# A change to a kernel

A Trainium2 kernel in Tile. Each change is traced through the code before it is run; then its result is given, and at the end why.

## The inputs

From the reference program:

~~~python
D_MODEL = 1024
BATCH = 1
SEQ = 512
DEPTH = 2
GRID_W = 64
EPS = 1e-6
A_HEADS = 8
A_KV_HEADS = 2
A_HEAD_DIM = 64
A_GROUP = A_HEADS // A_KV_HEADS
A_BLOCK = 128
ROPE_THETA = 10000.0
ROPE_FREQS = A_HEAD_DIM // 4
DN_HEADS = 8
DN_DK = 64
DN_DV = 64
DN_CONV_W = 5
DN_CHUNK = 64
D_FF = 2816
FFN_CONV_W = 3
N_BRANCH = 2
A_Q = A_HEADS * A_HEAD_DIM
A_KV = A_KV_HEADS * A_HEAD_DIM
DN_QK = DN_HEADS * DN_DK
DN_V = DN_HEADS * DN_DV
SPLIT_SIZES = (A_Q, A_KV, A_KV, DN_QK, DN_QK, DN_V, 2 * DN_HEADS, 2 * DN_HEADS, DN_V, N_BRANCH * D_MODEL)
N_IN = A_Q + 2 * A_KV + 2 * DN_QK + 2 * DN_V + 4 * DN_HEADS + N_BRANCH * D_MODEL
HEAD_DIM = 64
Q_BLOCK = 128
NSA_HEADS = 8
NSA_KV_GROUPS = 2
NSA_CMP_LEN = 32
NSA_CMP_STRIDE = 16
NSA_CMP_HIDDEN = 128
NSA_SEL_LEN = 64
NSA_SEL_TOPK = 16
NSA_WINDOW = 512
FORCE_SCORE = 1e9
NSA_WIDTH = NSA_HEADS * HEAD_DIM
NSA_KV_WIDTH = NSA_KV_GROUPS * HEAD_DIM
FOX_HEADS = 8
FOX_WIDTH = FOX_HEADS * HEAD_DIM
MEM_LEN = 256
MEM_HEADS = 4
def setup_inputs(seed=0):
    out = dict(first_inputs(seed))
    for name, value in second_inputs(seed + 1).items():
        if name != "x":
            out[name + "_2"] = value
    return out
def setup_inputs(seed=0):
    import zlib
    import numpy as np
    out = dict(_drawn_inputs(seed))
    spreads = {}
    factors = {'q_norm_g': 8.0,
     'k_norm_g': 8.0,
     'norm_g_2': 4.244,
     'mem_norm_g_2': 8.0,
     'nsa_q_norm_2': 8.0,
     'nsa_k_norm_2': 8.0,
     'cmp_pe_k_2': 8.0,
     'cmp_pe_v_2': 5.955,
     'fox_q_norm_2': 8.0,
     'fox_k_norm_2': 8.0,
     'mem_q_norm_2': 8.0,
     'mem_k_norm_2': 8.0}
    for name, (base, spread) in spreads.items():
        noise = np.random.default_rng([zlib.crc32(name.encode()), seed]).standard_normal(out[name].shape)
        drawn = base * np.exp(spread * noise) if base else spread * noise
        out[name] = jnp.asarray(drawn.astype(out[name].dtype))
    for name, factor in factors.items():
        out[name] = (out[name] * factor).astype(out[name].dtype)
    return out
~~~

## The kernel

This version passes the check below. Parts that the changes do not touch are left out, as marked.

~~~python
from collections import deque
import numpy as np
import concourse.bass as bass
from concourse import mybir
F32 = mybir.dt.float32
F32R = mybir.dt.float32r
BF16 = mybir.dt.bfloat16
I32 = mybir.dt.int32
AF = mybir.ActivationFunctionType
ALU = mybir.AluOpType
AX = mybir.AxisListType
PSUM = bass.MemoryType.PSUM
DRAM = bass.MemoryType.DRAM
LAG = [61, 156, 40]
QUEUE = mybir.DependencyInfo(mybir.DependencyClass.NoSync, mybir.DependencyReason.DATA)
# ... lines 16 to 23 left out
def _const_arrays():
# ... lines 25 to 30 left out
    c["blk2"] = (i[:, None] // 64 == np.arange(2)[None, :]) * 1.0
    c["neg"] = np.where(i[None, :] > i[:, None], NEG, 0.0)
    c["negf"] = np.where(i[:, None] % 64 <= i[None, :64], 0.0, NEG)
    c["negb"] = np.where(i[:, None] % 64 >= i[None, :64], 0.0, NEG)
    deca, decb = np.zeros((128, 128)), np.zeros((128, NT, 64))
    for b in range(4):
        for part in range(2):
            for half in range(2):
                deca[32 * b + 2 * half + part, 64 * half : 64 * half + 64] = 1.0
            for t in range(NT):
                decb[32 * b + 4 + 4 * part + t, t] = -1.0
    sel = np.zeros((128, 8))
    for h in range(8):
        sel[h, h] = sel[32 + h, h] = 1.0
    c["sel"] = sel
    c["deca"], c["decb"] = deca, decb.reshape(128, 256)
    c["uf"] = (same & le) * 1.0
    c["ub"] = (same & ge) * 1.0
    c["uall"] = same * 1.0
    c["utri"] = le * 1.0
    selp = np.zeros((128, 4, 128))
    for hh in range(4):
        for par in range(2):
            for base in (0, 32):
                selp[base + 2 * hh + par, hh, 64 * par : 64 * par + 64] = 1.0
    c["selp"] = selp.reshape(128, 512)
    t = np.arange(T)
    n = np.arange(32)
    ok = (n[None, :] < 31) & (n[None, :] * 16 + 31 <= t[:, None])
    c["cmpneg"] = np.where(ok, 0.0, NEG).reshape(NT, 128, 32).transpose(1, 0, 2).reshape(128, 128)
    c["cmpflag"] = (t >= 31).reshape(NT, 128).T * 1.0
    def tm(a):
        return a.reshape(NT, 128, 64).transpose(1, 0, 2).reshape(128, 256)
    f = np.float32
    inv = (f(10000.0) ** (-np.arange(16, dtype=f) / f(16))).astype(f)
    ang = np.stack([(t // 64).astype(f)[:, None] * inv, (t % 64).astype(f)[:, None] * inv], axis=1)
    co, si = np.cos(ang), np.sin(ang)
    c["c1"] = tm(np.stack([co, co], axis=2))
    c["s1"] = tm(np.stack([-si, si], axis=2))
    inv = (f(10000.0) ** (-np.arange(32, dtype=f) / f(32))).astype(f)
    ang = t.astype(f)[:, None] * inv
    co, si = np.cos(ang), np.sin(ang)
    c["c2"] = tm(np.concatenate([co, co], axis=1))
    c["s2"] = tm(np.concatenate([-si, si], axis=1))
    return {k: np.ascontiguousarray(v, dtype=np.float32) for k, v in c.items()}
_CONSTS = _const_arrays()
_COFF, _o = {}, 0
for _k, _v in _CONSTS.items():
    _COFF[_k] = (_o, _v.shape[1])
    _o += _v.shape[1]
def bc(ap, n):
    u = ap.unsqueeze(len(ap.shape))
    return u.to_broadcast(list(ap.shape) + [n])
def bch(ap, n, axis):
    u = ap.unsqueeze(axis)
    s = list(ap.shape)
    s.insert(axis, n)
    return u.to_broadcast(s)
class Net:
    def __init__(self, tc, I, consts, out):
        self.tc, self.nc, self.I, self.out = tc, tc.nc, I, out
        self.consts = consts
        nc = tc.nc
        self.V, self.G, self.S, self.PE = nc.vector, nc.gpsimd, nc.scalar, nc.tensor
        self.n = 0
        self._ctx = []
        self.bg, self.debt, self.after = [], 0.0, None
        self.aid, self.share = (0.0, 0.0), [0.0, 0.0]
        self.last, self.behind, self.begun, self.pin = deque(maxlen=LAG[0]), False, False, 0
    def pool(self, name, **kw):
        cm = self.tc.tile_pool(name=name, **kw)
        p = cm.__enter__()
        return p, cm
    def gpool(self, name, **kw):
        p, cm = self.pool(name, **kw)
        self._ctx.append(cm)
        return p
    def close(self):
        self.pgc.__exit__(None, None, None)
        for cm in reversed(self._ctx):
            cm.__exit__(None, None, None)
    def share_banks(self, on):
        self.flush()
        self.pgc.__exit__(None, None, None)
        self.pg, self.pgc = self.pool("pg", bufs=1 if on else 3, space=PSUM)
        self.ps = ((self.pg, "as"), (self.pg, "at")) if on else ((self.pa, "pa"), (self.pt, "pt"))
    def t(self, pool, shape, tag, dtype=F32, bufs=None):
        self.n += 1
        kw = {} if bufs is None else {"bufs": bufs}
        return pool.tile(list(shape), dtype, name=f"{tag}_{self.n}", tag=tag, **kw)
    def push(self, name, *gens):
        self.bg += [(name, g) for g in gens]
    def step(self):
        try:
            self.behind = self.begun = True
            return next(self.bg[0][1])
        except StopIteration:
            self.bg.pop(0)
            self.begun = False
            return 0.0
        finally:
            self.behind = False
    def pull(self, c):
        self.debt += c
        while self.bg and self.debt > 0:
            self.debt -= self.step()
        if not self.bg:
            self.debt = min(self.debt, 0.0)
    def need(self, name):
        while any(n == name for n, _ in self.bg):
            self.step()
    def lead(self, gens, amid=True):
        norm = self.g_end_norm()
        steps = [g for g, n in gens for _ in range(n)]
        at = [len(steps)] * 2
        if amid and steps:
            at = [8, 14]
        for i, g in enumerate(steps):
            if i in at:
                self.after = next(norm)
            next(g)
        for _ in norm:
            pass
        self.after = None
        self.led = [g for g, _ in gens]
    def follow(self):
        for g in self.led:
            self.run(g)
    def flush(self):
        if self.bg and self.begun:
            n = len(self.bg)
            while len(self.bg) == n:
                self.step()
        self.begun = False
    def run(self, gen, r=0.0, *also):
        w = self.weave((gen, 1.0), *also)
        while True:
            try:
                self.pull(next(w) * r)
            except StopIteration as e:
                return e.value if also else e.value[0]
    @staticmethod
    def weave(*streams):
        at = [0.0] * len(streams)
        out = [None] * len(streams)
        live = set(range(len(streams)))
        while live:
            k = min(live, key=lambda i: (at[i] / streams[i][1], i))
            try:
                c = next(streams[k][0])
                at[k] += c
                yield c
            except StopIteration as e:
                out[k] = e.value
                live.discard(k)
        return out
# ... lines 187 to 192 stand in the diff
        if not self.behind:
            self.last.append(ins.ins.name)
        elif self.last:
            self.tc.add_manual_dep(ins.ins, self.last[self.pin], QUEUE, reason="behind the foreground")
        return ins
    def tr(self, out, in_):
        k = in_.shape[0]
        return self.pe(self.PE.transpose(out, in_, self.ident[0:k, 0:k]))
    def tt(self, out, a, b, op, eng=None):
        return (eng or self.V).tensor_tensor(out, a, b, op)
    def stt(self, out, a, s, b, op0, op1):
        return self.V.scalar_tensor_tensor(out, a, s, b, op0, op1)
    def act(self, out, in_, f=AF.Copy, **kw):
        return self.S.activation(out, in_, f, **kw)
    def split(self, hi, lo, src, scale=None):
        if scale is None:
            self.act(hi, src)
            self.tt(lo, src, hi.bitcast(F32), ALU.subtract)
        else:
            self.act(hi, src, AF.Copy, scale=scale)
            self.stt(lo, src, scale, hi.bitcast(F32), ALU.mult, ALU.subtract)
    def rsqrt(self, y, v, post=1.0):
        shape = [v.shape[0], int(np.prod(v.shape[1:]))]
        V = self.V
        a = self.t(self.sm, shape, "nw")
        b = self.t(self.sm, shape, "nwb")
        V.tensor_scalar(a.bitcast(I32), v.bitcast(I32), 1, None, ALU.logical_shift_right)
        V.tensor_scalar(b.bitcast(I32), a.bitcast(I32), -1, 0x5F3759DF, ALU.mult, ALU.add)
        for it in range(3):
            self.tt(a, b, b, ALU.mult)
            self.stt(a, a, -0.5, v, ALU.mult, ALU.mult)
            last = it == 2
            self.stt(y if last and post == 1.0 else b, a, 1.5, b, ALU.add, ALU.mult)
        if post != 1.0:
            V.tensor_scalar(y, b, post, None, ALU.mult)
    def softplus(self, y, x, n):
        V = self.V
        p = x.shape[0]
        e = self.t(self.sm, [p, n], "spe", bufs=1)
        z = self.t(self.sm, [p, n], "spz", bufs=1)
        q = self.t(self.sm, [p, n], "spq", bufs=1)
        w = self.t(self.sm, [p, n], "spw", bufs=1)
        self.stt(e, x, -1.0, x, ALU.mult, ALU.max)
        self.act(e, e, AF.Exp, scale=-1.0)
        V.tensor_scalar(z, e, 2.0, None, ALU.add)
        V.reciprocal(w, z)
        self.tt(z, w, e, ALU.mult)
        self.tt(q, z, z, ALU.mult)
        V.tensor_scalar(w, q, 1.0 / 17, None, ALU.mult)
        for k in (15, 13, 11, 9, 7, 5, 3):
            self.stt(w, w, 1.0 / k, q, ALU.add, ALU.mult)
        self.stt(w, w, 1.0, z, ALU.add, ALU.mult)
        V.tensor_scalar(z, x, 0.0, None, ALU.max)
        self.stt(y, w, 2.0, z, ALU.mult, ALU.add)
    def const(self, pool, name, rows=128, cols=None, tag=None):
        o, w = _COFF[name]
        w = cols or w
        a = self.t(pool, [rows, w], tag or "c_" + name, bufs=None if tag else 1)
        self.nc.sync.dma_start(a, self.consts[0:rows, o : o + w])
        return a
    def setup(self):
        nc, I = self.nc, self.I
# ... lines 255 to 259 left out
        self.pa = self.gpool("pa", bufs=2, space=PSUM)
        self.pt = self.gpool("pt", bufs=2, space=PSUM)
# ... lines 262 to 284 left out
        for k, name in enumerate(("norm_mix_g", "norm_ffn_g", "norm_g_2", "mem_norm_g_2")):
# ... lines 286 to 309 left out
    def col_pieces(self, o, pieces):
        for r, nrow in pieces:
            ps = self.t(self.pt, [128, T], "pt")
            self.tr(ps[:, 0:nrow], r[0:nrow, :])
            self.V.tensor_copy(self.cols[:, o : o + nrow], ps[:, 0:nrow])
            o += nrow
    def row(self, pool, name, l, n, part=0, tag=None):
# ... lines 317 to 322 left out
    def wload(self, w, k0, nk, cols):
        nc_ = sum(n for _, n in cols)
        st = self.t(self.wp, [128, 512], "st", bufs=3)
        st, wh, wl = (
            a[:, 0 : nk * nc_].rearrange("p (k n) -> p k n", k=nk)
            for a in (st, self.t(self.wp, [128, 512], "wh", F32R), self.t(self.wp, [128, 512], "wl", F32R))
        )
# ... lines 330 to 337 left out
        eng = None
        if self.share[k] >= 1.0:
            self.share[k] -= 1.0
            eng = self.G
        self.tt(wl, st, wh.bitcast(F32), ALU.subtract, eng)
# ... lines 343 to 385 left out
    def g_tm32(self, w, cols, ps):
        wh, wl = self.wload(w, 0, NK, cols)
# ... lines 388 to 396 left out
        for t in range(NT):
            self.tr(ps[:, 32 * t : 32 * t + 32], d[:, 128 * t : 128 * t + 128])
# ... lines 399 to 401 left out
    def put_x(self, k, x, gcol, spill=True):
        if spill:
            self.nc.gpsimd.dma_start(self.xd[:, k, :], x)
        if gcol is None:
# ... lines 406 to 412 left out
        if self.s1 is None:
# ... lines 414 to 417 left out
    def g_end_norm(self):
        ps = self.t(self.pt, [128, T], "pt")
        for t in range(NT):
            last = self.mm(ps[:, t : t + 1], self.s1[:, 128 * t : 128 * t + 128], self.ones)
        yield last
# ... lines 423 to 429 left out
        for t in range(NT):
            last = self.mm(ps[:, 128 * t : 128 * t + 128], self.rt[:, t : t + 1].to_broadcast([128, 128]), self.ident)
        yield last
        self.R = self.t(self.xp, [128, T], "R")
        self.normed = self.act(self.R, ps).ins.name
# ... lines 435 to 437 left out
    def load_x(self, kind=0, lead=None):
        ld, xi = self.xin, self.xi
        self.begin_x()
        for k in range(NK):
            ps = self.t(self.pt, [128, T], "pt")
            for t in range(NT):
                last = self.tr(ps[:, 128 * t : 128 * t + 128], xi[:, t, 128 * k : 128 * k + 128])
# ... lines 445 to 447 left out
        self.after = last
        self.late()
        self.after = None
        self.lead(lead() if lead else [], False)
        self.xinc.__exit__(None, None, None)
    def residual(self, pool, w, K, hh, hl, scale, gcol, lead=None):
        old = self.xd
        self.begin_x()
        def evac(i, ps):
# ... lines 457 to 463 left out
            self.put_x(i, xn, gcol, spill=gcol is not None)
            if gcol is None:
                self.store(pool, i, xn)
        self.gemm_fm(w, K, 0, D, hh, hl, evac)
        if gcol is not None:
            self.lead(lead() if lead else [])
    def store(self, pool, k, xn):
        ps = self.t(self.pt, [128, T], "pt")
        for t in range(NT):
            self.tr(ps[:, 128 * t : 128 * t + 128], xn[:, 128 * t : 128 * t + 128])
# ... lines 474 to 493 left out
    def ffn(self, l, gcol, lead=None):
# ... lines 495 to 498 left out
        hh = [self.t(pool, [128, T], f"hh{i}", F32R, bufs=1) for i in range(nf)]
        hl = [self.t(pool, [128, T], f"hl{i}", F32R, bufs=1) for i in range(nf)]
        for f0 in range(0, nf, 2):
# ... lines 502 to 504 left out
            for i in range(2):
# ... lines 506 to 510 left out
                self.split(hh[f0 + i], hl[f0 + i], th)
        self.residual(pool, self.I["w_down"][l], D_FF, hh, hl, 0.5, gcol, lead)
        cm.__exit__(None, None, None)
    def small(self, n, tag, bufs=4):
        return self.t(self.sm, [128, n], tag, bufs=bufs)
    def rope_table(self, pool, tag, cs, g, a):
        c = self.t(pool, [128, NT, 64], tag + "c", bufs=1)
        s = self.t(pool, [128, NT, 64], tag + "s", bufs=1)
        cc, ss = (a.rearrange("p (t d) -> p t d", t=NT) for a in cs)
# ... lines 520 to 545 left out
    def head_ms(self, pool, ms, src, b, h0, tag="hsq", bufs=None):
# ... lines 547 to 549 left out
        for j in range(2):
            self.V.tensor_reduce(ms[:, 2 * b + j, h0 : h0 + nh], sq[:, j], AX.X, ALU.add)
    def head_r(self, r, ms, d, post, rt=None, rt2=None):
        _, nt, nh = ms.shape
        v = self.small(nt * nh, "hv", 2)
        vv = v.rearrange("p (t h) -> p t h", t=nt)
        self.tt(vv, ms, bc(rt2, nh), ALU.mult)
# ... lines 557 to 559 left out
        self.tt(r, y.rearrange("p (t h) -> p t h", t=nt), bc(rt, nh), ALU.mult)
    def scale_heads(self, x, r):
        for t in range(NT):
            self.tt(x[:, t], x[:, t], bc(r[:, t], x.shape[3]), ALU.mult, self.G)
    def bank(self, g):
        return self.t(self.pa, [128, T], "pa") if g else self.t(self.pt, [128, T], "pt")
    def to_fm(self, hi, lo, srcs):
        ps = self.t(self.pt, [128, T], "pt")
        n = 128 * len(srcs)
        for t, s in enumerate(srcs):
            self.tr(ps[:, 128 * t : 128 * t + 128], s)
        self.split(hi, lo, ps[:, 0:n])
    def to_heads(self, a, srcs):
        ps = self.t(self.pt, [128, T], "pt")
        for t, s in enumerate(srcs):
            self.tr(ps[:, 128 * t : 128 * t + 128], s)
        for i in range(2):
            hs, ls = slice(64 * i, 64 * i + 64), slice(64 - 64 * i, 128 - 64 * i)
            self.split(a[i][hs], a[i][ls], ps[hs])
# ... lines 579 to 584 left out
    def g_attn(self, pool, qk, v, hd, nkeys, mult, po, first=True, last=True, causal=False, extra=None, hp=None):
        for t in range(NT):
# ... lines 587 to 591 left out
            qs = slice(128 * t, 128 * t + 128)
            more = causal or extra is not None
            for i, (a, b) in enumerate(qk):
                self.mm(ps[:, 0:n], a[:, qs], b[:, 0:n], i == 0, i == len(qk) - 1 and not more)
            if extra is not None:
                extra(ps[:, 0:n], n, not causal)
            if causal:
                self.mm(ps[:, qs], self.identb, self.negb16["neg"], False, True)
            nb = self.small(1, "anb")
            self.V.tensor_reduce(nb, ps[:, 0:n], AX.X, ALU.max, negate=True)
# ... lines 602 to 606 left out
            m = mult(t) if mult is not None else None
            if m is not None:
# ... lines 609 to 616 left out
            for j in range(n // 128):
                self.tr(pt[:, 128 * j : 128 * j + 128], p[:, 128 * j : 128 * j + 128])
            src = pt[:, 0:n].rearrange("p (j q) -> p j q", q=128)
            half = slice(128 * (t % 2), 128 * (t % 2) + 128)
            self.split(ph[:, 0 : n // 128, half], pl[:, 0 : n // 128, half], src)
            if t % 2 == 1:
                for j in range(n // 128):
                    c = 128 if causal and j == t else 0
                    cs = slice(128 * (t - 1) + c, 128 * (t + 1))
                    s, e = first and t == 1 and j == 0, last and t == NT - 1 and j == n // 128 - 1
                    if len(v[j]) == 1:
                        self.mm(po[:, cs], v[j][0], ph[:, j, c:256], s, False, True)
                        self.mm(po[0:hd, cs], v[j][0][:, 0:hd], pl[:, j, c:256], False, e, True)
                    else:
                        self.mm(po[:, cs], v[j][0], ph[:, j, c:256], s, False, True)
                        self.mm(po[:, cs], v[j][1], ph[:, j, c:256], False, False, True)
                        self.mm(po[:, cs], v[j][0], pl[:, j, c:256], False, e, True)
            yield 3.0
    def v_tiles(self, pool, ng, bufs=None):
# ... lines 636 to 641 left out
    def g_grid_inputs(self, l, qd, kd, vd):
        w = self.I["w_in"][l]
        pool, cm = self.pool(f"gi{l}", bufs=2)
        cs = self.const(pool, "c1"), self.const(pool, "s1")
        tq = self.rope_table(pool, "tq", cs, self.row(pool, "q_norm_g", l, 64), 2)
        tk = self.rope_table(pool, "tk", cs, self.row(pool, "k_norm_g", l, 64), 2)
# ... lines 648 to 672 left out
        for t in range(NT):
            for u in range(2):
                self.tt(k2[:, t, :, u, :], kr[t // 2][:, t % 2], bc(rk[:, t, :], 64), ALU.mult, self.G)
        for g in range(2):
            out(kd[:, g], [k2[:, t, g].rearrange("p u d -> p (u d)") for t in range(NT)], False)
        for c in range(2):
# ... lines 679 to 687 left out
            for i in range(2):
                src = [qb[:, t, 2 * i : 2 * i + 2, :].rearrange("p h d -> p (h d)") for t in range(NT)]
                out(qd[:, 2 * c + i], src, True)
        cm.__exit__(None, None, None)
    def g_grid_attention(self, l, pool, hp, qd, kd, vd, ad):
        for h in range(8):
            g, hs = h // 4, slice(64 * (h % 2), 64 * (h % 2) + 64)
            if h % 4 == 0:
                k = self.t(pool, [128, 2, T], "k", F32R, bufs=1)
                self.nc.gpsimd.dma_start(k, kd[:, g])
# ... lines 698 to 700 left out
            if h % 2 == 0:
                q = self.t(pool, [128, 2, T], "q", F32R)
                self.nc.gpsimd.dma_start(q, qd[:, h // 2])
# ... lines 704 to 708 left out
            self.act(a[hs], po[64:128])
            self.tt(a[hs], a[hs], po[0:64], ALU.add)
            if h % 2 == 1 and h < 7:
                self.nc.sync.dma_start(ad[:, h // 2, :], a)
# ... lines 713 to 717 left out
        for f in range(3):
            a = self.t(pool, [128, T], "p", bufs=3)
            self.nc.sync.dma_start(a, ad[:, f, :])
            self.split(o[0][f], o[1][f], a)
        return o
    def g_dn_gates(self, l, pool, ep, ip):
# ... lines 724 to 726 left out
        dtb, alog = self.row(ip, "dn_dt_bias", l, 16), self.row(ip, "dn_a_log", l, 16)
# ... lines 728 to 756 left out
        eg, eg3 = tm("eg", pool)
# ... lines 758 to 760 left out
        for d, u in ((0, "uf"), (1, "ub")):
            for t in range(NT):
                self.mm(ps[64 * d : 64 * d + 8, 128 * t : 128 * t + 128], g3[:, t, 8 * d : 8 * d + 8], U[u])
            r = slice(64 * d, 64 * d + 8)
# ... lines 765 to 790 left out
        for c in range(8):
            t, half = c // 2, self.blk2[:, c % 2 : c % 2 + 1].to_broadcast([128, 64])
            for par in range(2):
                for d in range(2):
                    rhs = g3[:, t, 8 * d : 8 * d + 8].rearrange("p (h b) -> p h b", b=2)[:, :, par]
                    self.mm(p4[64 * par : 64 * par + 64, c if d == 0 else 7 - c, d, :], half, rhs)
        self.act(gt, p4, AF.Exp)
        return beta3, fac, kds3, eg3, gt
    def g_dn_inputs(self, l, pool, ip, g):
# ... lines 800 to 802 left out
        for kind in range(3):
            dst = self.t(pool, [128, NT, 256], "tm" + "qkv"[kind], bufs=2)
            out["qkv"[kind]] = dst
            def evac(i, ps, kind=kind, dst=dst):
# ... lines 807 to 819 left out
                for t in range(NT):
                    self.tr(pt[:, 128 * t : 128 * t + 128], a[:, 128 * t : 128 * t + 128])
                p3 = pt.rearrange("p (t n) -> p t n", t=NT)
                self.act(dst[:, :, 128 * i : 128 * i + 128], p3, AF.Copy, scale=0.5 if kind == 2 else 1.0)
                if kind < 2:
                    sq = self.t(ip, [128, T], "cvt")
                    self.act(sq, pt, AF.Square)
                    self.V.tensor_reduce(ms[:, kind, :, 2 * i : 2 * i + 2],
                                         sq.rearrange("p (t h d) -> p t h d", t=NT, h=2), AX.X, ALU.add)
# ... lines 829 to 834 left out
        for kind in range(2):
            a = out["qkv"[kind]].rearrange("p t (h d) -> p (t h) d", d=64)
            self.tt(a, a, bc(r[:, 16 * kind : 16 * kind + 16], 64), ALU.mult)
        return out
    def g_dn_decay(self, l, pool, g, G):
        beta3, (fa, fb), kds3, eg3, gt = G
        E = [self.t(pool, [128, 4, NT, 64], "e4", bufs=4) for d in range(2)]
        for d in range(2):
            rows = slice(32 * (2 * g + d), 32 * (2 * g + d) + 12)
            mask = bch(self.negb16["negf" if d == 0 else "negb"], NT, 1)
            for h in range(0, 4, 2):
# ... lines 846 to 853 left out
                self.tt(e, e, bc(beta3[:, :, ch : ch + 2].rearrange("p t c -> p c t"), 64), ALU.mult, self.G)
                yield 1.2
        return E
    def g_dn_solve(self, l, pool, ep, sp, g, x, E):
        V = self.V
        fm = {}
        for k in "kq":
            f = self.t(sp, [128, 2, T], "fm", bufs=4)
            fm[k] = [f[:, hh] for hh in range(2)]
            for hh in range(2):
                pt = self.bank(g)
                for t in range(NT):
                    self.tr(pt[:, 128 * t : 128 * t + 128], x[k][:, t, 128 * hh : 128 * hh + 128])
                self.act(fm[k][hh], pt)
# ... lines 868 to 870 left out
        qk = self.t(pool, [128, 2, 16, 64], "qk")
        def heads(x, par):
            return x.rearrange("p (hh b t) n -> p hh b (t n)", hh=2, b=2)[:, :, par]
        for src in "kq":
            for par in range(2):
                ps = self.bank(g)
                ks = slice(64 * par, 64 * par + 64)
                for hh in range(2):
                    for c in range(8):
                        t, a = c // 2, c % 2
                        cs = slice(64 * c, 64 * c + 64)
                        o = 256 * hh + 64 * t
                        self.mm(ps[64 * a : 64 * a + 64, o : o + 64], fm["k"][hh][ks, cs], fm[src][hh][ks, cs])
                p3 = ps.rearrange("p (m n) -> p m n", m=2)
                for d in range(2):
                    e = heads(E[d].rearrange("p h t n -> p (h t) n"), par)
                    if src == "q":
                        self.tt(heads(qk[:, d], par), p3, e, ALU.mult)
                    else:
                        dst = heads(BB[:, 0] if d == 0 else bnb, par)
# ... lines 891 to 897 left out
        for Q in range(4):
            s = slice(32 * Q, 32 * Q + 32)
            o = 32 * (Q % 2)
            self.act(dg[s], bb[s, :, o : o + 32])
        V.transpose(L, dg.rearrange("p c r -> p r c"))
        for j in range(1, 31):
            m = 31 - j
            tv = tmp[:, 0 : m * j].rearrange("p (a b) -> p a b", b=j)
            self.tt(tv, L[:, j + 1 :, j : j + 1].to_broadcast([128, m, j]),
                    L[:, j : j + 1, 0:j].to_broadcast([128, m, j]), ALU.mult)
            self.tt(L[:, j + 1 :, 0:j], L[:, j + 1 :, 0:j], tv, ALU.add)
            yield 0.3 + 2.2e-3 * m * j
        V.memset(L.rearrange("p a b -> p (a b)")[:, 0 : 1024 : 33], 1.0)
        O1, O2 = (self.t(sp, [128, 32, 32], "fm", bufs=4) for _ in range(2))
        TT = self.t(pool, [128, 2, 16, 64], "T")
        V.transpose(O1.rearrange("p c r -> p r c"), L)
        V.transpose(O2.rearrange("p c r -> p r c"), L.rearrange("p r c -> p c r"))
        for Q in range(4):
            s = slice(32 * Q, 32 * Q + 32)
            o = 32 * (Q % 2)
            self.act(TT[s, 0, :, o : o + 32], O1[s, 0:16])
            self.act(TT[s, 1, :, o : o + 32], O2[s, 16:32])
            z = TT[s, 0, :, 0:32] if Q % 2 else TT[s, 1, :, 32:64]
            self.G.memset(z, 0.0)
            yield R1[7]
        ps = self.bank(g)
        for m in range(16):
            for a in range(2):
                for d in range(2):
                    i, o = 64 * a + 32 * d, 64 * a + 32 * (1 - d)
                    B = BB[i : i + 32, 0, m, 32:64] if d == 0 else bnb[i : i + 32, m, 0:32]
                    R = O2[i : i + 32, m] if d == 0 else O1[i : i + 32, 16 + m]
                    self.mm(ps[o : o + 32, 32 * m : 32 * m + 32], B, R)
        W = self.t(ep, [128, 16, 32], "e4", bufs=4)
        self.act(W.rearrange("p m n -> p (m n)"), ps)
        yield R1[7]
        ps = self.bank(g)
        for m in range(16):
            for a in range(2):
                for d in range(2):
                    o, i = 64 * a + 32 * d, 64 * a + 32 * (1 - d)
                    R = O1[i : i + 32, m] if d == 0 else O2[i : i + 32, 16 + m]
                    self.mm(ps[o : o + 32, 32 * m : 32 * m + 32], W[i : i + 32, m, :], R)
        p3 = ps.rearrange("p (m n) -> p m n", n=32)
        for a in range(2):
            s = slice(64 * a, 64 * a + 32)
            V.tensor_copy(TT[s, 0, :, 32:64], p3[s])
            s = slice(64 * a + 32, 64 * a + 64)
            self.act(TT[s, 1, :, 0:32], p3[s])
        yield R1[7]
        return (TT[:, 0], TT[:, 1]), qk
    def g_dn_scan(self, l, pool, g, x, G, tt_, qk, od):
        beta3, fac, kds3, eg3, gt = G
        V = self.V
        o = od[g]
        half = [slice(0, 64), slice(64, 128)]
        S = None
        for i in range(NT):
            toks = (i, NT - 1 - i)
            kd, kes = [], []
            eng = self.G if i else V
            qps = self.bank(g)
            for d in range(2):
                t = toks[d]
                hs = slice(8 * d + 4 * g, 8 * d + 4 * g + 4)
                k4 = x["k"][:, t, :].rearrange("p (h n) -> p h n", h=4)
                q4 = x["q"][:, t, :].rearrange("p (h n) -> p h n", h=4)
                ke = self.t(pool, [128, 4, 64], f"kq{g}")
                self.tt(ke, k4, bc(eg3[:, t, hs], 64), ALU.mult, eng)
                kes.append(ke)
                b = self.t(pool, [128, 4, 64], f"kd{d}{g}", bufs=1)
                self.tt(b, k4, bc(kds3[:, t, hs], 64), ALU.mult, eng)
                kd.append(b)
                qd = self.t(pool, [128, 4, 64], f"kq{g}")
                self.tt(qd, q4, bc(eg3[:, t, hs], 64), ALU.mult, eng)
                for hh in range(2):
                    c = 256 * d + 128 * hh
                    self.tr(qps[:, c : c + 128], qd[:, 2 * hh : 2 * hh + 2].rearrange("p h n -> p (h n)"))
            qf = self.t(pool, [128, 2, 2, 128], f"qf{g}", bufs=1)
# ... lines 977 to 986 stand in the diff
            yield 3.0
            for n in (2 * i, 2 * i + 1):
# ... lines 989 to 1017 stand in the diff
                        new = X[cs[d] % 2][:, 6:8]
                        if S is None:
                            V.tensor_copy(Sn[:, d], new)
                        else:
                            sg = self.t(pool, [128, 2, 64], f"Sg{d}{g}", bufs=1)
# ... lines 1023 to 1039 stand in the diff
                    dst = o[:, :, 64 * cs[d] : 64 * cs[d] + 64]
                    if n < 4:
                        self.act(dst, X[a][:, 4:6])
                    else:
                        self.tt(dst, dst, X[a][:, 4:6], ALU.add)
                    if n > 0:
                        for par in range(2):
                            dp = dst[half[par]]
                            self.tt(dp, dp, X[par][half[par], 2 * d : 2 * d + 2], ALU.add)
                if n < 7:
                    S = Sn
    def g_dn_out(self, l, pool, zd, od, out):
        z = [self.t(pool, [128, T], "z", bufs=4) for _ in range(4)]
        rr = self.t(pool, [128, T], "rr", F32R, bufs=1)
        self.G.memset(rr.bitcast(F32), 0.0)
        ms = self.small(32, "oms", 2)
        m3 = ms.rearrange("p (t h) -> p t h", t=NT)
        for f in range(4):
            self.nc.sync.dma_start(z[f], zd[:, f, :])
            sq = self.t(pool, [128, T], "sq")
            self.act(sq, od[f // 2][:, f % 2], AF.Square)
            ps = self.bank(f % 2)
            for t in range(NT):
                last = self.mm(ps[:, 2 * t : 2 * t + 2], sq[:, 128 * t : 128 * t + 128], self.blk2)
            self.V.tensor_copy(m3[:, :, 2 * f : 2 * f + 2], ps[:, 0:8].rearrange("p (t h) -> p t h", t=NT))
        yield last
        self.V.tensor_scalar(ms, ms, 1.0 / 64, EPS, ALU.mult, ALU.add)
        r = self.small(32, "orr", 2)
        self.rsqrt(r, ms)
        ps = self.bank(0)
        for t in range(NT):
            last = self.tr(ps[0:8, 128 * t : 128 * t + 128], r[:, 8 * t : 8 * t + 8])
        self.act(rr[0:8], ps[0:8])
        self.tt(rr[32:40], ps[0:8], rr[0:8].bitcast(F32), ALU.subtract)
        yield last
        banks = [self.bank(f % 2) for f in range(4)]
        for f in range(4):
            last = self.mm(banks[f], self.selp[:, f], rr)
        yield last
        gcol = self.cols[:, 184 + l : 185 + l]
        for f in range(4):
            o = od[f // 2][:, f % 2]
            self.stt(o, o, gcol, banks[f], ALU.mult, ALU.mult)
            self.tt(o, o, z[f], ALU.mult)
            self.split(out[0][f], out[1][f], o)
    def g_tanh(self, w, c0, ncols, dst, silu=False):
        def evac(i, ps):
            a = self.t(self.gp, [128, T], "tha", bufs=1)
            self.stt(a, ps, 0.5, self.R, ALU.mult, ALU.mult)
            z = self.t(self.gp, [128, T], "thz")
            self.act(z, a, AF.Tanh)
            if silu:
                self.stt(z, z, 1.0, a, ALU.add, ALU.mult)
            self.nc.sync.dma_start(dst(i), z)
        return self.g_fm(w, D, c0, ncols, self.xh, self.xl, evac, width=128)
    def tanh_tiles(self, w, c0, n, dst, silu=False):
        return [self.g_tanh(w, c0 + 128 * f, 128, lambda i, f=f: dst(f), silu) for f in range(n)]
    def delta_net(self, l, od, inputs, attention):
        pool, cm = self.pool(f"dn{l}", bufs=2)
        ep, ecm = self.pool(f"dne{l}", bufs=4, side="right")
        ip, icm = self.pool(f"dni{l}", bufs=4)
        def prepare():
            G = yield from self.g_dn_gates(l, pool, ep, ip)
# ... lines 1103 to 1141 left out
    def mixer(self, l):
        self.last = deque(self.last, maxlen=LAG[0])
        I = self.I
# ... lines 1145 to 1147 left out
        ad = self.t(self.dr, [128, 4, T], f"ad{l}")
        qd = self.t(self.dr, [128, 4, 2, T], f"qd{l}")
        kd = self.t(self.dr, [128, 2, 2, T], f"kd{l}")
# ... lines 1151 to 1161 left out
        inputs = self.g_grid_inputs(l, qd, kd, vd)
        oa, hcm = self.delta_net(l, od, inputs, lambda pool, hp: self.g_grid_attention(l, pool, hp, qd, kd, vd, ad))
# ... lines 1164 to 1185 left out
        self.after = None
# ... lines 1187 to 1203 left out
    def g_mem_inputs(self, l, pool):
        I, V = self.I, self.V
        ip, cm = self.pool(f"mi{l}", bufs=2)
        g = self.col(3, l)
        ms = self.small(2, "mms", 2)
        m2 = self.small(4, "mms2", 2).rearrange("p (t k) -> p t k", t=2)
        mt = []
        for t in range(2):
# ... lines 1212 to 1214 left out
            for k in range(2):
                j = self.t(ip, [128, T], "hsq")
                i = self.act(j, a[:, T * k : T * k + T], AF.Square, accum_out=m2[:, t, k : k + 1])
                self.tc.add_manual_dep(i.ins, self.normed, QUEUE, reason="behind the norm")
# ... lines 1219 to 1226 left out
        for k in range(NK):
            ps = self.t(self.pt, [128, T], "pt")
            for t in range(2):
                self.tr(ps[:, 128 * t : 128 * t + 128], mt[t][:, 128 * k : 128 * k + 128])
# ... lines 1231 to 1244 left out
        K = []
        for c in range(2):
            for t in range(2):
                self.tt(kr[c][:, t], kr[c][:, t], bc(rk[:, t, 2 * c : 2 * c + 2], 128), ALU.mult)
# ... lines 1249 to 1252 left out
        vv = []
        for c in range(2):
# ... lines 1255 to 1260 left out
            vv.append((vh, vl))
        cm.__exit__(None, None, None)
        return K, vv
    def g_mem_query(self, l, pool):
        I = self.I
        ip, cm = self.pool(f"mq{l}", bufs=2)
        g = self.t(ip, [128, 128], "g", bufs=1)
        self.tt(g, self.row(ip, "mem_q_norm_2", l, 128), self.row(ip, "mem_k_norm_2", l, 128), ALU.mult)
        Q = []
# ... lines 1270 to 1286 left out
    def g_nsa_compress(self, l, pool, cs):
        I, V = self.I, self.V
        w = I["w_in_2"][l]
        ip, cm = self.pool(f"nc{l}", bufs=2)
        cs = tuple(a.rearrange("p (t d) -> p t d", t=NT) for a in cs)
        src = [self.t(ip, [128, NT, 128], f"src{i}", bufs=1) for i in range(2)]
        def evac(b, ps):
            k = ps[:, :, 0:128].rearrange("p t (h d) -> p t h d", d=64)
            kb = self.t(ip, [128, 2, 2, 64], "kb")
            self.rope(ip, kb, k, cs, b, 1)
# ... lines 1297 to 1303 left out
        for i, kind in enumerate("kv"):
# ... lines 1305 to 1316 left out
            self.tr(ps[:, 0:16], pe)
# ... lines 1318 to 1320 left out
            for t in range(NT):
                self.tr(ps[:, 128 * t : 128 * t + 128], src[i][:, t])
            X = self.t(ip, [128, 2, 8, 66], "X", bufs=1)
            V.memset(X[:, 1, :, 64:66], 0.0)
            tok = ps.rearrange("p (n m b) -> p b m n", m=8, b=2)
            for g in range(2):
                for b in range(2):
                    for k in range(2):
                        rows = slice(64 * b, 64 * b + 64)
                        self.tt(X[rows, k, :, 32 * g : 32 * g + 32], tok[64 * g : 64 * g + 64, b],
                                bc(pet[rows, 8 * k : 8 * k + 8], 32), ALU.add)
            ps = self.t(self.pt, [128, T], "pt")[0:64, 0:128]
            for m in range(16):
                k = m // 8
                self.mm(ps, X[:, k, m % 8, k : k + 64], w1[m], m == 0, m == 15)
            th = self.t(ip, [64, 128], "cth")
            self.act(th, ps, AF.Tanh, scale=0.5)
            hs = self.t(ip, [64, 128], "chs")
            self.stt(hs, th, 1.0, ps, ALU.add, ALU.mult)
            ps = self.t(self.pt, [128, T], "pt")
            self.tr(ps[:, 0:64], hs)
            if kind == "k":
# ... lines 1343 to 1352 left out
                g0 = self.row(ip, "nsa_k_norm_2", l, 64, 0)
                kd = self.t(ip, [64, 2, 64], "ckd")
                for u in range(2):
                    self.stt(kd[:, u], ps, r, g0[0:64], ALU.mult, ALU.mult)
                ps = self.t(self.pt, [128, T], "pt")
                self.tr(ps[:, 0:64], kd.rearrange("p u d -> p (u d)"))
# ... lines 1359 to 1361 left out
            else:
# ... lines 1363 to 1370 left out
                for hh in range(4):
                    r, g = slice(32 * hh, 32 * hh + 32), hh // 2
                    self.split(vc[r, hh, 0], vc[r, hh, 1], ps[r, 64 * g : 64 * g + 64])
# ... lines 1374 to 1377 left out
    def g_nsa_inputs(self, l, pool, fg):
        I, V = self.I, self.V
        w = I["w_in_2"][l]
        rp, rcm = self.pool(f"nr{l}", bufs=1)
        cs = self.const(rp, "c2"), self.const(rp, "s2")
        tq = self.rope_table(rp, "tq", cs, self.row(rp, "nsa_q_norm_2", l, 64), 1)
        tks = [
            self.rope_table(rp, f"tk{b}", cs, self.row(rp, "nsa_k_norm_2", l, 64, b + 1, f"gk{b}"), 1) for b in range(2)
        ]
        kc, vc = yield from self.g_nsa_compress(l, pool, cs)
        ip, cm = self.pool(f"ni{l}", bufs=2)
        Q = []
# ... lines 1390 to 1403 left out
        K, vv = [], []
        for br in range(2):
# ... lines 1406 to 1420 left out
            kd = self.t(ip, [128, NT, 2, 2, 64], "qb")
            for t in range(NT):
                for u in range(2):
                    self.tt(kd[:, t, :, u, :], kr[t // 2][:, t % 2], bc(rk[:, t, :], 64), ALU.mult, self.G)
            kk = []
            for g in range(2):
                kh, kl = self.t(pool, [128, T], "kh", F32R, bufs=4), self.t(pool, [128, T], "kl", F32R, bufs=4)
                self.to_fm(kh, kl, [kd[:, t, g].rearrange("p u d -> p (u d)") for t in range(NT)])
                kk.append((kh, kl))
            K.append(kk)
            vv.append(v)
# ... lines 1432 to 1440 left out
        return Q, K, vv, kc, vc, gt
    def nsa_cmp(self, l, pool, Q, kc, gt, par):
# ... lines 1443 to 1447 left out
        self.tt(gf, gt[:, :, :, 0], bc(flag, 8), ALU.mult)
        ps = self.t(self.pa, [128, T], "pa")
        p4 = ps.rearrange("p (t h n) -> p t h n", t=NT, h=4)
        for t in range(NT):
            for hh in range(4):
                c = slice(32 * (hh // 2), 32 * (hh // 2) + 32)
                (a, ka), (b, kb) = self.pairs(Q[hh][par], kc[0][:, c], kc[1][:, c])
                qs = slice(128 * t, 128 * t + 128)
                self.mm(p4[:, t, hh], a[:, qs], ka, True, False)
                self.mm(p4[:, t, hh], b[:, qs], kb, False, True)
        def par_heads(a):
            return a.rearrange("p t (hh b) -> p t hh b", b=2)[:, :, :, par]
# ... lines 1460 to 1464 left out
        V.tensor_reduce(m, f, AX.X, ALU.max)
        self.tt(f, f, bc(m, 32), ALU.subtract)
        self.act(e.rearrange("p t h n -> p (t h n)"), e.rearrange("p t h n -> p (t h n)"), AF.Exp)
        sm = self.small(16, "csm", 2)
        V.tensor_reduce(sm, f, AX.X, ALU.add)
# ... lines 1470 to 1473 left out
        self.tt(f, f, bc(ri, 32), ALU.mult, self.G)
# ... lines 1475 to 1478 left out
    def g_nsa_attention(self, l, pool, N, zd, o):
        Q, K, vv, kc, vc, gt = N
        for h in (0, 2, 4, 6, 1, 3, 5, 7):
            if h < 2:
                ph, pl = self.nsa_cmp(l, pool, Q, kc, gt, h)
            g, hs = h // 4, slice(64 * (h % 2), 64 * (h % 2) + 64)
# ... lines 1485 to 1487 left out
            for br in range(2):
                yield from self.g_attn(
                    pool, self.pairs(Q[h // 2][h % 2], *K[br][g]), self.head_v(vv[br], g), 64, T,
# ... lines 1491 to 1493 left out
            self.gated_out(po, hs, zd, h // 2, o)
    def g_fox_inputs(self, l, pool, kp, fg):
        I, V = self.I, self.V
        w = I["w_in_2"][l]
        ip, cm = self.pool(f"fi{l}", bufs=2)
        bias = self.row(ip, "fox_f_bias_2", l, 8)
# ... lines 1500 to 1515 left out
        self.stt(g, self.row(ip, "fox_q_norm_2", l, 64), 0.125, self.row(ip, "fox_k_norm_2", l, 64), ALU.mult, ALU.mult)
        Q, K, vv = [], [], []
        for c in range(2):
            for kind in range(2):
# ... lines 1520 to 1534 left out
                for i in range(2):
# ... lines 1536 to 1540 left out
                    kd = self.t(ip, [128, NT, 2, 2, 64], "qb", bufs=3)
                    for t in range(NT):
                        for u in range(2):
                            h2 = slice(2 * i, 2 * i + 2)
                            self.tt(kd[:, t, :, u], b4[:, t, h2], bc(r[:, t, h2], 64), ALU.mult, self.G)
                    for j in range(2):
                        a = [self.t((pool, kp)[c], [128, T], n, F32R, bufs=4) for n in ("kh", "kl")]
                        self.to_fm(*a, [kd[:, t, j].rearrange("p u d -> p (u d)") for t in range(NT)])
# ... lines 1549 to 1554 left out
            vv.append(v)
        cm.__exit__(None, None, None)
        return Q, K, vv, cr
    def g_fox_attention(self, l, pool, Fx, zd, o):
        Q, K, vv, cr = Fx
        for h in range(8):
            hs = slice(64 * (h % 2), 64 * (h % 2) + 64)
            po = self.t(self.po, [128, T], "po")
            sel = self.sel[:, h : h + 1].to_broadcast([128, 128])
            def extra(out, n, last, sel=sel):
                self.mm(out, sel, cr[:, 0:n], False, last)
            yield from self.g_attn(
                pool, self.pairs(Q[h], *K[h]),
                self.head_v(vv[h // 4], h % 4), 64, T, None, po, causal=True, extra=extra,
            )
            self.gated_out(po, hs, zd, h // 2, o)
    def g_mem_attention(self, l, pool, Q, KV, zd, o):
        K, vv = KV
        for h in range(4):
            po = self.t(self.po, [128, T], "po")
            v = [tuple(a[:, t, 128 * (h % 2) : 128 * (h % 2) + 128] for a in vv[h // 2]) for t in range(2)]
# ... lines 1576 to 1578 left out
            self.gated_out(po, slice(0, 128), zd, h, o)
# ... lines 1580 to 1584 left out
    def block2(self, l, gcol, lead=None):
        self.last = deque(self.last, maxlen=LAG[1])
        I = self.I
# ... lines 1588 to 1596 left out
        def gates(i, f0=0, f1=8):
            tiles = self.tanh_tiles(w, 4896 + 1024 * i, 8, lambda f: thd[:, 8 * i + f, :])
            self.push(f"g{i}", *tiles[f0:f1])
        def zs(i, c0):
            self.push(f"z{i}", self.g_tanh(w, c0, 512, lambda f: zd[i][:, f, :], silu=True))
        def g_out(name, i, o, n, mx=None, width=128, tp=None):
            def evac(f, ps):
# ... lines 1604 to 1613 left out
                if mx is None:
# ... lines 1615 to 1620 left out
        KV = self.run(self.g_mem_inputs(l, pool), RATIO[0])
        Q = self.run(self.g_mem_query(l, pool), RATIO[1])
# ... lines 1623 to 1628 left out
        N = self.run(self.g_nsa_inputs(l, pool, fg), RATIO[3])
# ... lines 1630 to 1641 left out
        self.last = deque(self.last, maxlen=LAG[2])
# ... lines 1643 to 1664 left out
def build(tc, I, consts, out, plan=None, g0=0):
# ... lines 1666 to 1707 left out
~~~

## The check

Each version is built for the chip and then run in the instruction-level simulator with its race detector on. The run must end, and the outputs must be finite and agree with the reference within bounds. A version can fail by a data race, a semaphore race, a deadlock, NaN or inf, wrong values, a read of memory that it has not written, or a refusal by the build. The simulator fills memory that was never written with NaN and refuses most reads of bytes that still belong to an earlier tile. Tile gives a tile its slot at its first write; tiles of one tag take their slots in the order in which the code first writes them, while other ready work may be reordered; a deadlock over slots is found when the kernel is built. The race detector takes semaphore waits and drains, with what follows from them, as order. Queue order serves between TensorE's matmuls and transposes, except in the row-tile case below; on another engine it does not order a compute instruction's write after an earlier compute instruction's read, whatever the distance. It also counts as data races, when nothing orders them, two engines on one PSUM bank and 32-partition quadrant, reads included; two matmuls from different row tiles of one tiling mode into one bank and quadrant; and two Pool instructions in which different Q7 cores both read or both write the same 16 partitions, the cores being counted from each operand's start partition. A wait on an engine's compute instruction covers its earlier compute instructions. Most reads of SBUF or PSUM bytes last written under another tensor's name are refused, padding included.

## Change 1, to the kernel above

~~~diff
--- before.py
+++ after.py
@@ -187,6 +187,13 @@
     def mm(self, out, lhsT, rhs, start=True, stop=True, skip=False):
         kw = {"skip_group_check": True} if skip else {}
         return self.pe(self.PE.matmul(out, lhsT, rhs, start=start, stop=stop, **kw))
+    def turns(self, mms):
+        last = None
+        for out, lhsT, rhs in mms:
+            i = self.mm(out, lhsT, rhs)
+            if last is not None:
+                self.tc.add_manual_dep(i.ins, last.ins.name, QUEUE, reason="row tiles in turns")
+            last = i
     def pe(self, ins):
         if self.after is not None:
             self.tc.add_manual_dep(ins.ins, self.after.ins.name, QUEUE, reason="behind the norm")
@@ -977,10 +984,9 @@
             self.act(qf.rearrange("p d h n -> p (d h n)"), qps)
             wps = [self.bank(g) for _ in range(2)]
             for d in range(2):
-                for a in range(2):
-                    for h in (0, 1, 2, 3):
-                        oc = 128 * d + 64 * (h // 2)
-                        self.mm(wps[a][half[h % 2], oc : oc + 64], kes[d][half[a], h], tt_[d][half[a], 4 * h + toks[d]])
+                self.turns((wps[a][half[h % 2], 128 * d + 64 * (h // 2) : 128 * d + 64 * (h // 2) + 64],
+                            kes[d][half[a], h], tt_[d][half[a], 4 * h + toks[d]])
+                           for h in range(4) for a in range(2))
             wt = self.t(pool, [128, 2, 2, 2, 64], f"wt{g}", bufs=1)
             for a in range(2):
                 self.act(wt[:, a].rearrange("p d h n -> p (d h n)"), wps[a][:, 0:256])
@@ -989,29 +995,22 @@
                 cs = (n, 7 - n)
                 X = [self.bank(g).rearrange("p (s n) -> p s n", n=64) for _ in range(2)]
                 y = self.t(pool, [128, 4, 64], f"y{g}")
-                for h in range(4):
-                    for d in range(2):
-                        a = cs[d] % 2
-                        vv = x["v"][half[a], toks[d], 64 * h : 64 * h + 64]
-                        self.mm(X[a][half[a], h], tt_[d][half[a], 4 * h + toks[d]], vv)
+                ad = [(cs[d] % 2, d) for d in range(2)]
+                self.turns((X[a][half[a], h], tt_[d][half[a], 4 * h + toks[d]],
+                            x["v"][half[a], toks[d], 64 * h : 64 * h + 64]) for h in range(4) for a, d in ad)
                 for a in range(2):
                     self.act(y[half[a]], X[a][half[a], 0:4])
                 yield 1.0
                 if n > 0:
-                    for par in range(2):
-                        for hh in range(2):
-                            for d in range(2):
-                                a = cs[d] % 2
-                                self.mm(X[par][half[a], 4 + hh], wt[half[par], a, d, hh], S[half[par], d, hh])
+                    self.turns((X[par][half[a], 4 + hh], wt[half[par], a, d, hh], S[half[par], d, hh])
+                               for hh in range(2) for a, d in ad for par in range(2))
                     yield 1.5
                     for par in range(2):
                         yv = y.rearrange("p (hh b) n -> p hh b n", b=2)[:, :, par]
                         self.tt(yv, yv, X[par][:, 4:6], ALU.subtract)
                 if n < 7:
-                    for d in range(2):
-                        a = cs[d] % 2
-                        for h in range(4):
-                            self.mm(X[a][half[h % 2], 6 + h // 2], kd[d][half[a], h], y[half[a], h])
+                    self.turns((X[a][half[h % 2], 6 + h // 2], kd[d][half[a], h], y[half[a], h])
+                               for h in range(4) for a, d in ad)
                     yield 1.5
                     Sn = self.t(pool, [128, 2, 2, 64], f"S{g}")
                     for d in range(2):
@@ -1023,17 +1022,12 @@
                             self.tt(sg, S[:, d], bc(gt[:, n, d, 2 * g : 2 * g + 2], 64), ALU.mult, self.G)
                             self.tt(Sn[:, d], sg, new, ALU.add)
                 if n > 0:
-                    for par in range(2):
-                        for d in range(2):
-                            a = cs[d] % 2
-                            for hh in range(2):
-                                qs = qf[half[par], d, hh, 64 * a : 64 * a + 64]
-                                self.mm(X[par][half[par], 2 * d + hh], S[half[par], d, hh], qs)
+                    self.turns((X[par][half[par], 2 * d + hh], S[half[par], d, hh],
+                                qf[half[par], d, hh, 64 * a : 64 * a + 64])
+                               for a, d in ad for hh in range(2) for par in range(2))
                     yield 1.0
-                for d in range(2):
-                    a, t = cs[d] % 2, toks[d]
-                    for h in range(4):
-                        self.mm(X[a][half[h % 2], 4 + h // 2], y[half[a], h], qk[half[a], d, 4 * h + t])
+                self.turns((X[a][half[h % 2], 4 + h // 2], y[half[a], h], qk[half[a], d, 4 * h + toks[d]])
+                           for h in range(4) for a, d in ad)
                 yield 1.0
                 for d in range(2):
                     a = cs[d] % 2
~~~

### Trace

1. The diff, in order.
 - Hunk 1 adds `turns`, which issues matmuls through `self.mm` and ties each to the one before with a `QUEUE` edge.
 - Hunk 2 reorders the `wps` matmuls: two banks of tag "pt" (g=0) or "pa" (g=1), 8 per `d`.
 - Hunk 3a introduces `ad` and chains the writes to `X[a][half[a], h]`, in the order they had.
 - Hunk 3b reorders the writes to `X[par][half[a], 4 + hh]`.
 - Hunk 3c reorders the state update into `X[a][half[h % 2], 6 + h // 2]`.
 - Hunk 4a reorders the query products into `X[par][half[par], 2 * d + hh]`.
 - Hunk 4b reorders the products with `qk` into `X[a][half[h % 2], 4 + h // 2]`.
 - No tile, pool, tag or explicit semaphore is added.

2. Is `turns` legal as Python and as a call on the builder? `pe` ends in `return ins` and `mm` returns it, so `i.ins` and `last.ins.name` exist. The call has the form of the one in `pe`: `add_manual_dep(ins.ins, self.after.ins.name, QUEUE, ...)`. Each edge runs from a newer matmul to an older one. Each generator expression is the only argument and is used up inside the call, so the captured `d`, `X`, `S` and `kd` hold their current values. `ad` clashes with no argument of `g_dn_scan(self, l, pool, g, x, G, tt_, qk, od)`. Closed.

3. Do removed loop variables leave a stale name? `a` was set in the removed loops and is used later in `self.act(dst, X[a][:, 4:6])`. The context line `a = cs[d] % 2` sets it directly before, and `new = X[cs[d] % 2][:, 6:8]` does not use `a`. `t` was set in the last removed loop; the tail after it uses `cs[d]`, `n`, `par` and `half`, never `t`. The new lines write `toks[d]` where `t` stood. No stale name remains.

4. Hunk 2 by hand, d=0: h0 a0 goes to wps[0] partitions 0-63, columns 0-63, with operands on partitions 0-63. h0 a1 goes to wps[1] partitions 0-63, operands on partitions 64-127. h1 a0 goes to wps[0] partitions 64-127; h2 uses columns 64-127. The last, h3 a1, goes to wps[1] partitions 64-127, columns 64-127. For d=1 the columns are 128-255. The set of (output, lhsT, rhs) is that of the removed loops, and `act(wt[:, a], wps[a][:, 0:256])` finds all 256 columns written on both halves.

5. Can neighbouring matmuls now overlap in a forbidden way? The Trainium skill's PSUM page states that different row tiles must not write one bank and quadrant at the same time; that page calls it a collision. In hunk 2 the row tile is `half[a]` and the bank is `wps[a]`, so rows 0-63 write only wps[0] and rows 64-127 only wps[1]. The alternation makes neighbours run at once, but into different banks.

6. The same question for X. First trip n=0: cs=(0,7), so `ad`=[(0,0),(1,1)]. Middle n=3: cs=(3,4), `ad`=[(1,0),(0,1)]. Last n=7: cs=(7,0), `ad`=[(1,0),(0,1)]. The two parities always differ, since n and 7-n differ by an odd number.
 - 3a: operands `tt_[d][half[a]]` and `x["v"][half[a]]`, bank X[a].
 - 3b: operands `wt[half[par]]` and `S[half[par]]`, bank X[par].
 - 3c: operands `kd[d][half[a]]` and `y[half[a]]`, bank X[a].
 - 4a: operands `S[half[par]]` and `qf[half[par]]`, bank X[par].
 - 4b: operands `y[half[a]]` and `qk[half[a]]`, bank X[a].
 In every group the row tile index equals the bank index, within and across groups. No bank of X sees two row tiles.

7. Could a physical bank change row tile when a slot passes from one tile to the next? Within tag "pt", qps takes one slot, wps[0] the other, and wps[1] reuses qps's slot after `act(qf, qps)`. X then follows wps after the `wt` activations, and the X of n+1 follows the readers of the old X. Each reuse waits for readers on ACT or DVE, which themselves waited for the matmuls. All written regions have such readers: 0:4 through `y` and later the `dp` adds, 4:6 through the subtraction and `dst`, 6:8 through `new`. The order across row tiles therefore comes through semaphores, not merely the queue.

8. Does alternation change first-write order, or close a cycle over slots? wps[0] is still written first and wps[1] second. X is first written at h=0 by `ad[0]`: X[0] for even n, X[1] for odd n. The removed loop began with h=0, d=0 and the same `a`. With the new edge wps[0] h1 stands behind wps[1] h0, which waits for the release of qps. That release needs only `act(qf, qps)` and its transposes, issued earlier, and neither needs wps. Between n and n+1 the release of X needs the `dst` and `dp` reads, also earlier in the code. `turns` contains no yield, so no other stream's matmul falls inside a chain. No edge points forward.

9. Is any accumulation broken by the new interleaving? Every call uses `start=True, stop=True`. The PSUM page says such a matmul clears bits over bank and quadrants and overwrites its own output, while other bytes keep their data. Nothing in these banks accumulates, so order within a group does not alter values. In 4a, slots 0:4 of half[par] are overwritten after `act(y[half[a]], X[a][half[a], 0:4])` has read them; that is a same-tile write after read between PE and ACT, which Tile guards with a semaphore.

10. Are the values the same? Group 3b: hh 2 × d 2 × par 2 gives the 8 triples of the removed loops. 3c gives h 4 × d 2, with slots 6 and 7 on both halves of both banks. 4a gives 8 triples, with `64 * a : 64 * a + 64` built from the matching `a` of `ad`. 4b gives 8, with `4 * h + toks[d]` equal to the old `4 * h + t`. S is read only for n > 0, after Sn of the trip before was assigned.

11. Reads of banks against writes: `act(y[half[a]], X[a][half[a], 0:4])` waits for the matmuls into its bank, and the next PE write to X[par] waits for the read, since Tile serialises same-bank pairs of two engines within a tensor. The NoSync edges only add queue order between PE instructions and remove no wait.

12. Weighing: no fault was met. The riskiest new access is the back-to-back pair of row tiles, such as `X[0]` from partitions 0-63 beside `X[1]` from 64-127; it is closed by the pairing of `half[a]` with `X[a]` and `half[par]` with `X[par]` on every line. Lines left out cover how the streams are woven, but the edges stay within one uninterrupted call. The forecast is that the version passes.

Verdict before the run: it passes the check (chance of passing: 93 in 100).

### Result

The version deadlocked.

~~~text
DeadlockException: Deadlock detected!
Tile kd00_759_4038 (needed by I-4039, InstTensorTensor from kernel.py::209) is waiting for a slot of tag 'kd00' of pool 'dnc0' (bufs=1); all of that tag's slots are held by kd00_596_3381.
Tile kd10_762_4046 (needed by I-4047, InstTensorTensor from kernel.py::209) is waiting for a slot of tag 'kd10' of pool 'dnc0' (bufs=1); all of that tag's slots are held by kd10_599_3389.
Tile kd01_770_4084 (needed by I-4085, InstTensorTensor from kernel.py::209) is waiting for a slot of tag 'kd01' of pool 'dnc0' (bufs=1); all of that tag's slots are held by kd01_607_3427.
Tile kd11_773_4092 (needed by I-4093, InstTensorTensor from kernel.py::209) is waiting for a slot of tag 'kd11' of pool 'dnc0' (bufs=1); all of that tag's slots are held by kd11_610_3435.
Tile pt_603_3398 (needed by I-3400, InstMatmult from kernel.py::189) is waiting for a slot of tag 'pt' of pool 'pt' (bufs=2); all of that tag's slots are held by pt_594_3378, pt_602_3397.
Tile pa_614_3444 (needed by I-3446, InstMatmult from kernel.py::189) is waiting for a slot of tag 'pa' of pool 'pa' (bufs=2); all of that tag's slots are held by pa_605_3424, pa_613_3443.
Tile kq0_600_3391 (needed by I-3392, InstTensorTensor from kernel.py::209) is waiting for a slot of tag 'kq0' of pool 'dnc0' (bufs=2); all of that tag's slots are held by kq0_595_3379, kq0_598_3387.
Tile kq1_611_3437 (needed by I-3438, InstTensorTensor from kernel.py::209) is waiting for a slot of tag 'kq1' of pool 'dnc0' (bufs=2); all of that tag's slots are held by kq1_606_3425, kq1_609_3433.
Tile wh_1107_5660 (needed by I-5663, InstActivation from kernel.py::213) is waiting for a slot of tag 'wh' of pool 'wts' (bufs=4); all of that tag's slots are held by wh_1079_5526, wh_1084_5548, wh_1093_5592, wh_1102_5638.
Tile st_1122_5726 (needed by I-5729, InstDMACopy from kernel.py::340) is waiting for a slot of tag 'st' of pool 'wts' (bufs=3); all of that tag's slots are held by st_1106_5659, st_1111_5681, st_1116_5703.
[cut]
~~~

## Trying a fix

The list is cut, but its lines for kq0, kq1, pt and pa give the cycle. For g=0, qps is pt_594, wps is pt_602 and pt_603; kq0_595 and kq0_598 are ke of d=0 and d=1, kq0_600 is qd of d=1. That qd waits for a ke, both of which are held until the wps[1] products. wps[1] (I-3400) needs a bank, but qps awaits the transposes of that qd. Before the change wps[0] could finish alone from both ke and hand over its bank; in hunk 2 `self.turns` puts its h=1 product behind wps[1] h=0. Step 8 missed the kq slots. The repair must complete qps without wps: making and transposing both qd before either ke does so for both g, with no added buffer.

~~~diff
--- before.py
+++ after.py
@@ -968,6 +968,14 @@
                 t = toks[d]
                 hs = slice(8 * d + 4 * g, 8 * d + 4 * g + 4)
+                q4 = x["q"][:, t, :].rearrange("p (h n) -> p h n", h=4)
+                qd = self.t(pool, [128, 4, 64], f"kq{g}")
+                self.tt(qd, q4, bc(eg3[:, t, hs], 64), ALU.mult, eng)
+                for hh in range(2):
+                    c = 256 * d + 128 * hh
+                    self.tr(qps[:, c : c + 128], qd[:, 2 * hh : 2 * hh + 2].rearrange("p h n -> p (h n)"))
+            for d in range(2):
+                t = toks[d]
+                hs = slice(8 * d + 4 * g, 8 * d + 4 * g + 4)
                 k4 = x["k"][:, t, :].rearrange("p (h n) -> p h n", h=4)
-                q4 = x["q"][:, t, :].rearrange("p (h n) -> p h n", h=4)
                 ke = self.t(pool, [128, 4, 64], f"kq{g}")
                 self.tt(ke, k4, bc(eg3[:, t, hs], 64), ALU.mult, eng)
@@ -976,9 +984,4 @@
                 self.tt(b, k4, bc(kds3[:, t, hs], 64), ALU.mult, eng)
                 kd.append(b)
-                qd = self.t(pool, [128, 4, 64], f"kq{g}")
-                self.tt(qd, q4, bc(eg3[:, t, hs], 64), ALU.mult, eng)
-                for hh in range(2):
-                    c = 256 * d + 128 * hh
-                    self.tr(qps[:, c : c + 128], qd[:, 2 * hh : 2 * hh + 2].rearrange("p h n -> p (h n)"))
             qf = self.t(pool, [128, 2, 2, 128], f"qf{g}", bufs=1)
             self.act(qf.rearrange("p d h n -> p (d h n)"), qps)
~~~

The two qd fill the kq slots, and each is free after its two transposes. So qps fills and `act` empties it without any wps product; wps[1] then gets that bank, and both ke fit the two kq slots. The next trip's qd wait only for wps products earlier in the code. Values and space are unchanged. The remaining risk is another slot cycle or race that this deadlock hid, in the chains on X; their two banks are released by earlier reads, so it looks small. Chance of passing: 86 in 100.

The patched version passed the check.

The run confirms that the deadlock is gone with all of the chains kept; the patched version was not run on a chip. The patch cures the fault for the check: the program's order changes, and no buffer is added. It gives up making the `ke` of d=0 ahead of its trip's `qd` transposes: that `ke` now waits for a slot that a `qd` frees, as the `ke` of d=1 did before. A separate tag for `qd` is another place to mend, untested here, and would take space. The word "must" in the try is too strict: a third bank for each of the tags "pt" and "pa" would break this cycle too, if PSUM has room for them; that is untested as well.

## Why change 1 failed

The case turns on Tile's slot rule: a slot passes on only after every use of the tile in it, and a `QUEUE` edge is one more thing those uses stand behind. Before the change no edge put a product into `wps[0]` behind one into `wps[1]`. Other ready work may be reordered, so all the products into `wps[0]` could go first, and `act(wt[:, 0]...)` freed its bank for `wps[1]`.

On a chip. The build stops while the instructions are being ordered, so no program exists and nothing reaches a chip.

The trace in hindsight. Step 8 went wrong. It said that the release of qps "needs only `act(qf, qps)` and its transposes, issued earlier, and neither needs wps". It took earlier in the code for free to run, and followed only the PSUM tags. The transposes read `qd`, which shares its tag `f"kq{g}"` with `ke`: four tiles per trip over two slots, and `kes` is read by the very matmuls being chained.

Step 7 took it as fixed that `wps[1]` reuses the slot of qps. In the kernel before the change it had to take that of `wps[0]`, since qps could not drain until matmuls into `wps[1]` had freed a `ke`.

Step 11 is true that no wait is removed, but passed over that an added edge can close a cycle through slots; likewise "No edge points forward" in step 8 is true and does not exclude one. The words "no other stream's matmul falls inside a chain" in step 8 hold for the order of the code alone: a `QUEUE` edge keeps two products in order, and other ready matmuls may be scheduled between them. Step 12 named the pairs of row tiles as the riskiest point, where the run of the patched version shows no fault; the risk lay in the slots.

To carry over. When a change adds order edges between instructions that use different tiles, check whether one tile had to be released before another could get its slot, and follow the tag of every tile that they read or write, in SBUF and in PSUM, to its release.
